# A change to a kernel

A Trainium2 kernel in Tile for eight cores. Each change is traced through the code before it is run; then its result is given, and at the end why.

## The inputs

From the reference program:

~~~python
D_MODEL = 1024
BATCH = 1
SEQ = 512
DEPTH = 2
N_MIXERS = 3
N_A = len(range(0, DEPTH, N_MIXERS))
N_B = len(range(1, DEPTH, N_MIXERS))
N_C = len(range(2, DEPTH, N_MIXERS))
N_SUBLAYERS = 3
N_MOD = 3
CONV_WIDTH = 31
N_HEADS = 16
HEAD_DIM = D_MODEL // N_HEADS
Q_BLOCK = 128
POOL_WINDOWS = (2, 4, 8, 16)
POOL_GROUPS = len(POOL_WINDOWS)
POOL_GROUP_DIM = D_MODEL // POOL_GROUPS
D_FF = ((8 * D_MODEL // 3 + 127) // 128) * 128
EPS = 1e-6
kernel_name = "hybrid_conv_stickbreak_pool_macaron"
_drawn_inputs = setup_float32
def setup_float32(seed: int = 0) -> dict:
    key = jax.random.key(0)
    ks = jax.random.split(key, 26)
    n = lambda k, shape, s: jax.random.normal(k, shape, jnp.float32) * s
    D, F, G = D_MODEL, D_FF, POOL_GROUP_DIM
    return {
        "x": n(ks[0], (BATCH, SEQ, D), 1.0),
        "c": n(ks[1], (BATCH, D), 1.0),
        "cond_w": n(ks[2], (D, D), D ** -0.5),
        "cond_b": n(ks[3], (D,), 0.02),
        "ada_w": n(ks[4], (DEPTH, D, N_SUBLAYERS * N_MOD * D), 0.1 * D ** -0.5),
        "ada_b": n(ks[5], (DEPTH, N_SUBLAYERS * N_MOD * D), 0.02),
        "norm_g": 1.0 + n(ks[6], (DEPTH, N_SUBLAYERS, D), 0.02),
        "ffn_w1": n(ks[7], (DEPTH, 2, D, F), D ** -0.5),
        "ffn_w3": n(ks[8], (DEPTH, 2, D, F), D ** -0.5),
        "ffn_w2": n(ks[9], (DEPTH, 2, F, D), F ** -0.5),
        "a_w_in": n(ks[10], (N_A, D, 2 * D), D ** -0.5),
        "a_b_in": n(ks[11], (N_A, 2 * D), 0.02),
        "a_dw": n(ks[12], (N_A, CONV_WIDTH, D), CONV_WIDTH ** -0.5),
        "a_dw_b": n(ks[13], (N_A, D), 0.02),
        "a_ln_g": 1.0 + n(ks[14], (N_A, D), 0.02),
        "a_ln_b": n(ks[15], (N_A, D), 0.02),
        "a_w_out": n(ks[16], (N_A, D, D), D ** -0.5),
        "a_b_out": n(ks[17], (N_A, D), 0.02),
        "b_w_qkv": n(ks[18], (N_B, D, 3 * D), D ** -0.5),
        "b_q_g": 1.0 + n(ks[19], (N_B, HEAD_DIM), 0.02),
        "b_k_g": 1.0 + n(ks[20], (N_B, HEAD_DIM), 0.02),
        "b_w_o": n(ks[21], (N_B, D, D), D ** -0.5),
        "p_w": n(ks[22], (N_C, POOL_GROUPS, G, G), G ** -0.5),
        "p_b": n(ks[23], (N_C, POOL_GROUPS, G), 0.02),
        "p_scale": 1.0 + n(ks[24], (N_C, D), 0.1),
    }
def setup_float32(seed=0):
    import zlib
    import numpy as np
    out = dict(_drawn_inputs(seed))
    spreads = {}
    factors = {'cond_b': 8.0,
     'a_b_in': 4.394,
     'a_ln_g': 4.194,
     'a_ln_b': 4.71,
     'a_b_out': 2.816,
     'b_q_g': 8.0,
     'b_k_g': 22.63}
    for name, (base, spread) in spreads.items():
        noise = np.random.default_rng([zlib.crc32(name.encode()), seed]).standard_normal(out[name].shape)
        drawn = base * np.exp(spread * noise) if base else spread * noise
        out[name] = __import__('jax').numpy.asarray(drawn.astype(out[name].dtype))
    for name, factor in factors.items():
        out[name] = (out[name] * factor).astype(out[name].dtype)
    return out
def setup_inputs():
    return {k: jnp.asarray(v).astype(jnp.bfloat16) for k, v in setup_float32(0).items()}
~~~

## The kernel

This version passes the check below.

~~~python
import concourse.bass as bass
import concourse.tile as tile
from concourse import mybir
BF = mybir.dt.bfloat16
F32 = mybir.dt.float32
I32 = mybir.dt.int32
AF = mybir.ActivationFunctionType
OP = mybir.AluOpType
AX8 = ("core_a", "core_b", "hbm")
GROUPS = [list(range(8))]
CHUNKS = [256, 256]
EPS = 1e-6
ET = mybir.EngineType
PSUM = bass.MemoryType.PSUM
def input_shard_spec():
    return {
        "cond_w": (None, AX8),
        "cond_b": (AX8,),
        "ada_w": (None, AX8, None),
        "ffn_w1": (None, None, None, AX8),
        "ffn_w3": (None, None, None, AX8),
        "ffn_w2": (None, None, AX8, None),
        "a_dw": (None, None, AX8),
        "a_dw_b": (None, AX8),
    }
def kernel(tc, ins, outs):
    nc = tc.nc
    out = outs[0]
    V, S, P, T_ = nc.vector, nc.scalar, nc.gpsimd, nc.tensor
    starts = [sum(CHUNKS[:i]) for i in range(len(CHUNKS))]
    NC = len(CHUNKS)
    TK = [n // 8 for n in CHUNKS]
    TO = [sum(TK[:i]) for i in range(NC)]
    SYNC = mybir.DependencyInfo(mybir.DependencyClass.Sync, mybir.DependencyReason.DATA)
    def bcl(ap, n):
        return ap.unsqueeze(len(ap.shape)).broadcast_to(list(ap.shape) + [n])
    def bcm(ap, n):
        return ap.unsqueeze(1).broadcast_to([ap.shape[0], n] + list(ap.shape[1:]))
    with (
        tc.tile_pool(name="wp", bufs=1) as wp,
        tc.tile_pool(name="fw", bufs=1) as fw,
        tc.tile_pool(name="hp", bufs=1) as hp,
        tc.tile_pool(name="rp", bufs=1) as rp,
        tc.tile_pool(name="tp", bufs=2) as tp,
        tc.tile_pool(name="sp", bufs=3) as sp,
        tc.tile_pool(name="adp", bufs=3) as adp,
        tc.tile_pool(name="g1", bufs=2, space=PSUM) as g1,
        tc.tile_pool(name="g2", bufs=4, space=PSUM) as g2,
        tc.tile_pool(name="sm", bufs=2, space=PSUM) as sm,
        tc.manual_schedule(engines={ET.PE, ET.Activation, ET.DVE, ET.SP}),
    ):
        st = {"clock": 0.0, "pe": None}
        def mm(*a, **k):
            i = T_.matmul(*a, **k)
            st["pe"] = i.ins
            st["clock"] += max(26.0, 0.5156 * a[2].free_size()) * 1e-3
            return i
        class Bulk(float):
            hold = False
        class Hold(Bulk):
            hold = True
        def run(threads):
            live = [[g, st["clock"], pr, None, False, True] for g, pr in threads]
            while live:
                pump()
                ok = [t for t in live if (t[3]() if t[3] else t[1] <= st["clock"] + 1e-6)]
                if not ok:
                    st["clock"] = min(t[1] for t in live if not t[3])
                    continue
                t = min(ok, key=lambda t: (t[4], t[5], t[2][0]))
                try:
                    d = next(t[0])
                    t[3] = d if callable(d) else None
                    t[4] = isinstance(d, Bulk)
                    t[5] = not (t[4] and d.hold)
                    t[1] = st["clock"] + (0 if callable(d) else d)
                except StopIteration:
                    live.remove(t)
        queue = []
        wd = []
        def load(dst, src, dep=None):
            i = nc.sync.dma_start(dst, src)
            if dep is not None:
                tc.add_manual_dep(i.ins, dep.name, SYNC, reason="pace")
            elif len(wd) >= 4:
                tc.add_manual_dep(i.ins, wd[-4].name, SYNC, reason="throttle")
            wd.append(i.ins)
        def pump(force=False):
            while queue and (force or queue[0][0] <= st["clock"]):
                _, fn = queue.pop(0)
                fn()
        r0 = wp.tile([9, 128], BF, name="r0")
        nc.scalar.dma_start(r0[0:8, :], ins["c"][0].rearrange("(a b) -> a b", b=128))
        nc.scalar.dma_start(r0[8:9, :], ins["cond_b"][:].unsqueeze(0))
        S.preload_act_table(AF.Silu)
        r3 = wp.tile([31, 128], BF, name="r3")
        nc.scalar.dma_start(r3[:, :], ins["a_dw"][0])
        condw = wp.tile([128, 8, 128], BF, name="condw")
        load(condw[:], ins["cond_w"][:, :].rearrange("(k p) f -> p k f", p=128))
        ada_sb = {}
        for l in range(2):
            for s in range(3):
                ada_sb[l, s] = adp.tile([128, 3072], BF, name=f"ada{l}{s}", tag="ada")
        def load_ada(l, s, a, b, dep=None):
            load(ada_sb[l, s][:, a:b], ins["ada_w"][l, :, s * 3072 + a: s * 3072 + b], dep)
        r1 = wp.tile([48, 128], BF, name="r1")
        rb = wp.tile([72, 2, 128], BF, name="rb")
        xn = tp.tile([128, 4, 1024], BF, name="xn", tag="at2", bufs=1)
        def load_x(i, j, dep=None):
            load(xn[:, i:j, :], ins["x"][0, i * 128:j * 128, :].rearrange("(i p) d -> p i d", p=128), dep)
        load_x(0, 1)
        load_x(1, 2)
        load_ada(0, 0, 0, 2048)
        i_ada = wd[-1]
        nc.sync.dma_start(rb[:], ins["ada_b"][:, :].rearrange("l (j p) -> j l p", p=128))
        nc.sync.dma_start(r1[:, :], ins["norm_g"][:, :, :].rearrange("l s (k p) -> (l s k) p", p=128))
        pid = nc.sync.partition_id()
        zer = wp.tile([128, 256], BF, name="zer")
        ident = wp.tile([128, 128], BF, name="ident")
        ones_m = wp.tile([128, 128], BF, name="ones_m")
        neg1 = wp.tile([128, 128], BF, name="neg1")
        ltri = wp.tile([128, 128], BF, name="ltri")
        one = wp.tile([128, 256], BF, name="one")
        msk = wp.tile([128, 2, 256], BF, name="msk")
        nmsk = wp.tile([128, 2, 256], BF, name="nmsk")
        ub = wp.tile([128, 32 + 512], BF, name="ub")
        P.memset(zer[:], 0.0)
        P.affine_select(ident[:], zer[:, 0:128], [[-1, 128]], OP.not_equal, 1.0, base=0, channel_multiplier=1)
        def more_constants():
            P.memset(ones_m[:], 1.0 / 1024.0)
            P.memset(ub[:, 0:32], 0.0)
            P.memset(neg1[:], -1.0)
            P.affine_select(ltri[:], neg1[:], [[-1, 128]], OP.is_gt, 0.0, base=0, channel_multiplier=1)
            P.memset(one[:], 1.0)
            for i in range(2):
                P.affine_select(msk[:, i, :], one[:], [[1, 256]], OP.is_gt, 0.0, base=-128 * i, channel_multiplier=-1)
                P.affine_select(nmsk[:, i, :], zer[:, 0:256], [[1, 256]], OP.is_gt, -1e30, base=-128 * i, channel_multiplier=-1)
        MS = [(0, 128), (128, 256), (256, 352)]
        wbuf = [(fw.tile([128, 2, 8, 352], BF, name=f"w13_{i}"), fw.tile([128, 3, 1024], BF, name=f"w2_{i}")) for i in range(2)]
        def ffn_pieces(l, s):
            w13, w2 = wbuf[s]
            r = []
            for i, nm in enumerate(("ffn_w1", "ffn_w3")):
                v = ins[nm][l, s].rearrange("(k p) f -> p k f", p=128)
                for a, b, k in [(0, 352, 0), (0, 352, 4)]:
                    e_ = k + 4
                    r.append(lambda dep, i=i, a=a, b=b, k=k, e_=e_, v=v: load(w13[:, i, k:e_, a:b], v[:, k:e_, a:b], dep))
            v = ins["ffn_w2"][l, s]
            r.append(lambda dep: load(w2[:, 0:2, :], v[0:256].rearrange("(m p) d -> p m d", p=128), dep))
            r.append(lambda dep: load(w2[0:96, 2, :], v[256:352], dep))
            return r
        f00 = ffn_pieces(0, 0)
        f00[0](None)
        f00[2](i_ada)
        for fn in (f00[1], f00[3], lambda d: load_x(2, 4, d), lambda d: load_ada(0, 0, 2048, 3072, d), f00[4], f00[5]):
            fn(wd[-2])
        xo = wp.tile([64, 1024], BF, name="xo")
        for c in range(NC):
            v = ins["x"][0, starts[c]:starts[c] + CHUNKS[c], :].rearrange("(r t) d -> r t d", t=TK[c])
            nc.sync.dma_start(xo[TO[c]:TO[c] + TK[c], :], v[bass.ds(pid, 1)].rearrange("r t d -> (r t) d"))
        r2 = wp.tile([29, 128], BF, name="r2")
        def small_loads():
            nc.sync.dma_start(r2[0:8, :], ins["a_ln_g"][0].rearrange("(a b) -> a b", b=128))
            nc.sync.dma_start(r2[8:16, :], ins["a_ln_b"][0].rearrange("(a b) -> a b", b=128))
            nc.sync.dma_start(r2[16:24, :], ins["a_b_out"][0].rearrange("(a b) -> a b", b=128))
            nc.sync.dma_start(r2[24:25, :], ins["a_dw_b"][:, :])
            nc.sync.dma_start(r2[25:27, :], ins["a_b_in"][0].rearrange("(w r p) -> r w p", w=2, r=8)[bass.ds(pid, 1)].rearrange("r w p -> (r w) p"))
            for h in range(2):
                nc.sync.dma_start(r2[27:28, h * 64:(h + 1) * 64], ins["b_q_g"][:, :])
                nc.sync.dma_start(r2[28:29, h * 64:(h + 1) * 64], ins["b_k_g"][:, :])
        win = wp.tile([128, 8, 2, 128], BF, name="win")
        wqkv = wp.tile([128, 8, 3, 128], BF, name="wqkv")
        wout = wp.tile([128, 8, 1024], BF, name="wout", tag="wout")
        wo_t = []
        def dyn(dst, src, nw, w):
            v = src.rearrange("(k p) (w r f) -> p k w r f", p=128, w=nw, r=8)
            nc.sync.dma_start(dst, v[:, :, w, bass.ds(pid, 1), :].rearrange("p k r f -> p k (r f)"))
        def wo_piece(k, dep):
            if not wo_t:
                wo_t.append(wp.tile([128, 8, 1024], BF, name="wo", tag="wout"))
            load(wo_t[0][:, k:k + 2, :], ins["b_w_o"][0, k * 128:(k + 2) * 128, :].rearrange("(k p) d -> p k d", p=128), dep)
        def plan():
            r = []
            def at(ts, fns):
                r.extend(zip(ts, fns))
            def adas(l, s):
                return [lambda a=a: load_ada(l, s, a, a + 1536, st["pe"]) for a in (0, 1536)]
            def ffns(l, s):
                return [lambda f=f: f(st["pe"]) for f in ffn_pieces(l, s)]
            at((1, 2), adas(0, 1))
            at((3,), [small_loads])
            at((5, 6.5), [lambda w=w: dyn(win[:, :, w, :], ins["a_w_in"][0], 2, w) for w in range(2)])
            at((8, 10), adas(0, 2))
            at((12, 14, 16, 18), [lambda k=k: load(wout[:, k:k + 2, :], ins["a_w_out"][0, k * 128:(k + 2) * 128, :].rearrange("(k p) d -> p k d", p=128), st["pe"]) for k in range(0, 8, 2)])
            at((20, 22, 24, 26, 28, 30), ffns(0, 1))
            at((32, 33.5), adas(1, 0))
            at((35, 37, 39, 41, 43, 45), ffns(1, 0))
            at((47, 49), adas(1, 1))
            at((51, 53), adas(1, 2))
            at((55, 57, 59), [lambda w=w: dyn(wqkv[:, :, w, :], ins["b_w_qkv"][0], 3, w) for w in range(3)])
            at((61, 63, 65, 67), [lambda k=k: wo_piece(k, st["pe"]) for k in range(0, 8, 2)])
            at((69, 71, 73, 75, 77, 79), ffns(1, 1))
            return r
        def allgather(dst, src, stream, pat="R p f -> S p R f"):
            with tc.collective(replica_groups=GROUPS, shared_outs=[dst], sems=1, stream=stream) as cc:
                (r,) = cc.sems
                inc = cc.remote_dma_broadcast_einops(dst, src, remote_sem=r, repeat=pat)
                cc.wait_inc(r, inc, acquire=[dst])
        def alltoall(dst, src, stream, pat="R p S f -> S p R f"):
            with tc.collective(replica_groups=GROUPS, shared_outs=[dst], sems=1, stream=stream) as cc:
                (r,) = cc.sems
                inc = cc.remote_dma_broadcast_einops(dst, src, remote_sem=r, rearrange=pat)
                cc.wait_inc(r, inc, acquire=[dst])
        def ex(n):
            return 1.0 + 0.0072 * n
        def transposed(rows, n, name):
            ps = sm.tile([128, 128], BF, name="ps_" + name, tag="sm")
            T_.transpose(ps[:, 0:n], rows, ident[0:n, 0:n])
            t = wp.tile([128, n], F32, name=name)
            (V.tensor_copy if name == "v0" else S.copy)(t[:], ps[:, 0:n])
            return t
        v0 = transposed(r0[:, :], 9, "v0")
        cT = wp.tile([128, 8], BF, name="cT")
        V.tensor_copy(cT[:], v0[:, 0:8])
        vdw = transposed(r3[:, :], 31, "vdw")
        V.tensor_scalar(vdw[:], vdw[:], 0.5, None, OP.mult)
        dg = tp.tile([128, 31, 128], BF, name="dg", tag="of", bufs=1)
        dgj = []
        def tap(n):
            for _ in range(n):
                if len(dgj) < 31:
                    j = len(dgj)
                    dgj.append(j)
                    V.tensor_scalar(dg[:, j, :], ident[:], vdw[:, j:j + 1], None, OP.mult)
        tap(16)
        ps = sm.tile([128, 1], F32, name="ps_e", tag="sm")
        for k in range(8):
            mm(ps[:], condw[:, k, :], cT[:, k:k + 1], start=k == 0, stop=k == 7)
        e = wp.tile([128, 1], BF, name="e")
        S.activation(e[:], ps[:], AF.Silu, bias=v0[:, 8:9])
        MOD = {}
        def ada_mm(cols, name):
            n = len(cols)
            ps = sm.tile([128, n], F32, name="ps_" + name, tag="sm")
            for col, (l, s, j) in enumerate(cols):
                mm(ps[:, col:col + 1], ada_sb[l, s][:, j * 128:(j + 1) * 128], e[:], start=True, stop=True)
            part = wp.tile([128, n], F32, name="pt_" + name)
            S.copy(part[:], ps[:])
            got = wp.tile([128, 8, n], F32, name="gt_" + name)
            allgather(got[:], part[:], "mod")
            return got
        def ada_red(got, l, s, j0, n, name):
            m = wp.tile([128, n], F32, name="md_" + name)
            V.tensor_reduce(m[:], got.rearrange("p r n -> p n r"), mybir.AxisListType.X, OP.add)
            V.tensor_add(m[:], m[:], vb[l][:, s * 24 + j0: s * 24 + j0 + n])
            return m
        def set_ss(l, s, m):
            gs = wp.tile([128, 8], F32, name=f"gs{l}{s}")
            V.scalar_tensor_tensor(gs[:], m[:, 8:16], 1.0, v1[:, (l * 3 + s) * 8:(l * 3 + s) * 8 + 8], OP.add, OP.mult)
            MOD[l, s, "sh"], MOD[l, s, "gs"] = m[:, 0:8], gs
        def set_gate(l, s, m):
            gt = wp.tile([128, 8], F32, name=f"gate{l}{s}")
            f = 1.0 if s == 1 else 0.5
            V.tensor_scalar(gt[:], m, f, f, OP.mult, OP.add)
            MOD[l, s, "gate"] = gt
        def newton(y, v):
            V.tensor_scalar(y.bitcast(I32), v.bitcast(I32), -0.5, 1597463007.0, OP.mult, OP.add)
            t = sp.tile(list(y.shape), F32, name="nt", tag="nt")
            u = sp.tile(list(y.shape), F32, name="nu", tag="nu")
            V.tensor_tensor(t[:], y, y, OP.mult)
            V.tensor_tensor(t[:], t[:], v, OP.mult)
            V.tensor_scalar(u[:], t[:], 0.37507803, -1.25126731, OP.mult, OP.add)
            V.tensor_tensor(u[:], u[:], t[:], OP.mult)
            V.scalar_tensor_tensor(y, u[:], 1.87619001, y, OP.add, OP.mult)
        ssx = wp.tile([128, 4], F32, name="ssx")
        rsx = wp.tile([128, 4], F32, name="rsx")
        xT = tp.tile([128, 4, 8, 128], BF, name="xT", tag="hc", bufs=1)
        def xsq(c):
            for i in range(starts[c] // 128, (starts[c] + CHUNKS[c]) // 128):
                j = tp.tile([128, 1024], BF, name="junk", tag="junk", bufs=1)
                S.activation(j[:], xn[:, i, :], AF.Square, accum_out=ssx[:, i:i + 1])
        def xscale(c):
            a, b = starts[c] // 128, (starts[c] + CHUNKS[c]) // 128
            V.tensor_scalar(ssx[:, a:b], ssx[:, a:b], 1.0 / 1024.0, EPS, OP.mult, OP.add)
            newton(rsx[:, a:b], ssx[:, a:b])
            for i in range(a, b):
                V.tensor_scalar(xn[:, i, :], xn[:, i, :], rsx[:, i:i + 1], None, OP.mult)
        def xtrans(c):
            r = []
            for i in range(starts[c] // 128, (starts[c] + CHUNKS[c]) // 128):
                ps = g2.tile([128, 8, 128], BF, name="ps_x", tag="g2")
                for k in range(8):
                    T_.transpose(ps[:, k, :], xn[:, i, k * 128:(k + 1) * 128], ident[:])
                r.append((i, ps))
            return r
        def xmod(r):
            sh, gs = MOD[0, 0, "sh"], MOD[0, 0, "gs"]
            for k in range(8):
                for i, ps in r:
                    o = xT[:, i, k, :]
                    if i % 2:
                        V.tensor_scalar(o, ps[:, k, :], gs[:, k:k + 1], sh[:, k:k + 1], OP.mult, OP.add)
                    else:
                        S.activation(o, ps[:, k, :], AF.Identity, scale=gs[:, k:k + 1], bias=sh[:, k:k + 1])
        xsq(0)
        g00 = ada_mm([(0, 0, j) for j in range(16)], "m00")
        xscale(0)
        vb = [transposed(rb[:, l, :], 72, f"vb{l}") for l in range(2)]
        v1 = transposed(r1[:, :], 48, "v1")
        xt0 = xtrans(0)
        set_ss(0, 0, ada_red(g00[:], 0, 0, 0, 16, "m00"))
        xmod(xt0)
        def xin(c):
            if c:
                yield 3.2
                xsq(c)
                xscale(c)
                yield 3.0
                r = xtrans(c)
                xmod(r)
                yield 2.0
        def h0(c):
            return lambda k: xT[:, starts[c] // 128:(starts[c] + CHUNKS[c]) // 128, k, :]
        def hk(hb):
            return lambda k: hb[:, :, k, :]
        xr = {}
        flag = set()
        st["clock"] = 0.0
        queue.extend(plan())
        SV = {}
        def at_clock(x):
            return max(0.0, x - st["clock"])
        def own_x():
            more_constants()
            for _ in range(5):
                yield 1.0
                tap(3)
            yield 1.5
            ps = sm.tile([128, 8, 64], BF, name="ps_xo", tag="sm")
            for k in range(8):
                T_.transpose(ps[:, k, :], xo[:, k * 128:(k + 1) * 128], ident[0:64, 0:64])
            for c in range(NC):
                xr[c] = wp.tile([128, 8, TK[c]], F32, name=f"xr{c}")
                S.copy(xr[c][:], ps[:, :, TO[c]:TO[c] + TK[c]])
        def taps():
            yield 8.0
            v2 = transposed(r2[:, :], 29, "v2")
            SV["v2"] = v2
            hbb = wp.tile([128, 1], F32, name="hbb")
            V.tensor_scalar(hbb[:], v2[:, 26:27], 0.5, None, OP.mult)
            SV["hbb"] = hbb
            qg = wp.tile([128, 1], F32, name="qg")
            V.tensor_scalar(qg[:], v2[:, 27:28], 0.125, None, OP.mult)
            SV["qg"] = qg
        def mods():
            yield 4.5
            g = ada_mm([(0, 0, j) for j in range(16, 24)], "m00g")
            yield 2.0
            set_gate(0, 0, ada_red(g[:], 0, 0, 16, 8, "m00g")[:])
            flag.add("gate00")
            for l, s, when in ((0, 1, 8.0), (0, 2, 16.0), (1, 0, 40.0), (1, 1, 54.0), (1, 2, 58.0)):
                yield at_clock(when)
                g = ada_mm([(l, s, j) for j in range(24)], f"m{l}{s}")
                yield 3.0
                m = ada_red(g[:], l, s, 0, 24, f"m{l}{s}")
                set_ss(l, s, m)
                set_gate(l, s, m[:, 16:24])
                if (l, s) == (0, 1):
                    gbo = wp.tile([128, 8], F32, name="gbo")
                    V.tensor_tensor(gbo[:], MOD[0, 1, "gate"][:], SV["v2"][:, 16:24], OP.mult)
                    SV["gbo"] = gbo
                flag.add(("mod", l, s))
        HB = {}
        def ffn(l, s, c, h):
            n, T = CHUNKS[c], TK[c]
            w13, w2 = wbuf[s]
            hid = tp.tile([128, 3, n], BF, name="hid", tag=f"hid{c}", bufs=1)
            for m, (a, b) in enumerate(MS):
                M = b - a
                ps = g1.tile([128, 2, n], F32, name="ps_g1", tag="g1")
                for i in range(2):
                    for k in range(8):
                        mm(ps[0:M, i, :], w13[:, i, k, a:b], h(k), start=k == 0, stop=k == 7)
                    if i == 0:
                        yield Hold(0)
                si = tp.tile([128, n], BF, name="si", tag=f"si{c}")
                S.activation(si[0:M, :], ps[0:M, 0, :], AF.Silu)
                V.tensor_tensor(hid[0:M, m, :], si[0:M, :], ps[0:M, 1, :], OP.mult)
                yield Bulk(0)
            if (l, s) == (0, 0):
                yield lambda: "gate00" in flag
            if (l, s) == (1, 1):
                yield lambda: "zheld" not in flag
            gate = MOD[l, 2 * s, "gate"]
            src = tp.tile([128, 8, 8, T], BF, name="rs_s", tag=f"rs_s{c}", bufs=1)
            cp = 512 // n
            na = 8 // cp
            def part(pt, d0, m):
                M = MS[m][1] - MS[m][0]
                for b in range(cp):
                    d = d0 + b
                    mm(pt[:, b, :], w2[0:M, m, d * 128:(d + 1) * 128], hid[0:M, m, :], start=m == 0 and b == 0, stop=m == 2, skip_group_check=True)
            def evict(pt, d0):
                for b in range(cp):
                    d = d0 + b
                    o = src[:, :, d, :]
                    i_ = pt[:, b, :].rearrange("p (r t) -> p r t", t=T)
                    if (d0 // cp) % 2:
                        V.tensor_scalar(o, i_, gate[:, d:d + 1], None, OP.mult)
                    else:
                        S.activation(o, i_, AF.Copy, scale=gate[:, d:d + 1])
            na2 = 2 if na >= 2 else na
            pts = [g2.tile([128, cp, n], F32, name="ps_g2", tag="g2") for _ in range(na2)]
            for m in range(2):
                for a in range(na2):
                    part(pts[a], a * cp, m)
            for a in range(na2):
                part(pts[a], a * cp, 2)
                evict(pts[a], a * cp)
            yield Bulk(0)
            for a in range(na2, na):
                pt = g2.tile([128, cp, n], F32, name="ps_g2", tag="g2")
                for m in range(3):
                    part(pt, a * cp, m)
                evict(pt, a * cp)
                yield Bulk(0)
            got = rp.tile([128, 8, 8 * T], BF, name="rs_d", tag=f"rs_d{c}", bufs=1)
            alltoall(got[:], src[:].rearrange("p r c t -> p r (c t)"), f"c{c}")
            yield 0.7 + ex(8 * T)
            ps = sm.tile([128, 8 * T], F32, name="ps_rs", tag="sm")
            for r in range(8):
                mm(ps[:], ident[:], got[:, r, :], start=r == 0, stop=r == 7)
            xv = xr[c][:].rearrange("p c t -> p (c t)")
            V.tensor_tensor(xv, xv, ps[:], OP.add)
        def rstd(ps, T):
            v = sp.tile([128, T], F32, name="nv", tag="nv")
            V.tensor_scalar(v[:], ps, EPS, None, OP.add)
            r = sp.tile([128, T], F32, name="nr", tag="nr")
            newton(r[:], v[:])
            return r
        def norm_ag(c, l, s, lat, pr):
            T = TK[c]
            sq = tp.tile([128, 8, T], BF, name="sq", tag=f"sq{c}", bufs=1)
            S.activation(sq[:], xr[c][:], AF.Square)
            if ("mod", l, s) not in flag and (l, s) != (0, 0):
                yield lambda: ("mod", l, s) in flag
            xg = tp.tile([128, 8, T], F32, name="xg", tag=f"xg{c}", bufs=1)
            V.tensor_tensor(xg[:], xr[c][:], bcl(MOD[l, s, "gs"][:], T), OP.mult)
            yield lat
            ps = sm.tile([128, T], F32, name="ps_st", tag="sm")
            for k in range(8):
                mm(ps[:], ones_m[:], sq[:, k, :], start=k == 0, stop=k == 7)
            r = rstd(ps[:], T)
            V.tensor_tensor(xg[:], xg[:], bcm(r[:], 8), OP.mult)
            hs = tp.tile([128, 8, T], BF, name="hs", tag=f"hs{c}", bufs=1)
            V.tensor_tensor(hs[:], xg[:], bcl(MOD[l, s, "sh"], T), OP.add)
            hb = hp.tile([128, 8, 8, T], BF, name="hb", tag=f"hb{c}", bufs=1)
            allgather(hb[:].rearrange("p r k t -> p r (k t)"), hs[:].rearrange("p k t -> p (k t)"), f"c{c}")
            HB[c] = hb
            pr[0] = (pr[0][0] + 1, c)
            yield Bulk(2.0 + ex(8 * T))
        def conv(c):
            n, T, t0 = CHUNKS[c], TK[c], starts[c]
            v2, hbb, gbo = SV["v2"], SV["hbb"], SV["gbo"]
            h = hk(HB[c])
            ps = g1.tile([128, 2, n], F32, name="ps_in", tag="g1")
            for i in (1, 0):
                for k in range(8):
                    mm(ps[:, i, :], win[:, k, i, :], h(k), start=k == 0, stop=k == 7)
                if i:
                    th = tp.tile([128, n], F32, name="th", tag="th")
                    S.activation(th[:], ps[:, 1, :], AF.Tanh, scale=0.5, bias=hbb[:])
                    yield Hold(0)
            au = tp.tile([128, n], F32, name="au", tag="au")
            V.tensor_scalar(au[:], ps[:, 0, :], v2[:, 25:26], None, OP.add)
            V.scalar_tensor_tensor(ub[:, 32 + t0:32 + t0 + n], th[:], 1.0, au[:], OP.add, OP.mult)
            flag.add(("u", c))
            V.tensor_tensor(xr[c][:], xr[c][:], bcl(gbo[:], T), OP.add)
            yield 1.3
            yield lambda: c == 0 or ("u", c - 1) in flag
            ps = g2.tile([128, n], F32, name="ps_cv", tag="g2")
            for j in range(31):
                mm(ps[:], dg[:, j, :], ub[:, 2 + t0 + j:2 + t0 + j + n], start=j == 0, stop=j == 30)
                if j % 8 == 7:
                    yield Hold(0)
            vs = tp.tile([128, 8, T], BF, name="vs", tag=f"vs{c}", bufs=1)
            S.activation(vs[:].rearrange("p r t -> p (r t)"), ps[:], AF.Identity, bias=v2[:, 24:25])
            vd = tp.tile([128, 8, T], BF, name="vd", tag=f"vd{c}", bufs=1)
            alltoall(vd[:], vs[:], f"c{c}")
            yield 0.7 + ex(T)
            ps = sm.tile([128, T], F32, name="ps_mu", tag="sm")
            for k in range(8):
                mm(ps[:], ones_m[:], vd[:, k, :], start=k == 0, stop=k == 7)
            mu = sp.tile([128, T], F32, name="mu", tag="mu")
            V.tensor_copy(mu[:], ps[:])
            vc = tp.tile([128, 8, T], F32, name="vc", tag=f"xg{c}", bufs=1)
            V.tensor_tensor(vc[:], vd[:], bcm(mu[:], 8), OP.subtract)
            sq = tp.tile([128, 8, T], BF, name="sq", tag=f"sq{c}", bufs=1)
            S.activation(sq[:], vc[:], AF.Square)
            V.tensor_tensor(vc[:], vc[:], bcl(v2[:, 0:8], T), OP.mult)
            yield 1.5
            ps = sm.tile([128, T], F32, name="ps_va", tag="sm")
            for k in range(8):
                mm(ps[:], ones_m[:], sq[:, k, :], start=k == 0, stop=k == 7)
            r = rstd(ps[:], T)
            V.tensor_tensor(vc[:], vc[:], bcm(r[:], 8), OP.mult)
            V.tensor_tensor(vc[:], vc[:], bcl(v2[:, 8:16], T), OP.add)
            sv = tp.tile([128, 8, T], BF, name="sv", tag=f"sv{c}", bufs=1)
            S.activation(sv[:], vc[:], AF.Silu)
            yield 2.6
            ps = g1.tile([128, 8, T], F32, name="ps_wo", tag="g1")
            for d in range(8):
                for k in range(8):
                    mm(ps[:, d, :], wout[:, k, d * 128:(d + 1) * 128], sv[:, k, :], start=k == 0, stop=k == 7)
            y = tp.tile([128, 8, T], F32, name="y", tag=f"y{c}", bufs=1)
            V.tensor_tensor(y[:], ps[:], bcl(MOD[0, 1, "gate"][:], T), OP.mult)
            V.tensor_tensor(xr[c][:], xr[c][:], y[:], OP.add)
        qT = wp.tile([128, 512], BF, name="qT")
        kT = wp.tile([128, 512], BF, name="kT")
        vv = wp.tile([128, 4, 128], BF, name="vv")
        def attn(c):
            n, T, t0 = CHUNKS[c], TK[c], starts[c]
            nt = n // 128
            v2, qg = SV["v2"], SV["qg"]
            hc = tp.tile([128, 8, n], BF, name="hc", tag="hc", bufs=1)
            hv, hb = hc[:].rearrange("p k (r t) -> p k r t", t=T), HB[c][:].rearrange("p r k t -> p k r t")
            V.tensor_copy(hv[:, :, 0:4, :], hb[:, :, 0:4, :])
            S.copy(hv[:, :, 4:8, :], hb[:, :, 4:8, :])
            yield 1.0
            ssq = sp.tile([128, nt, 4], F32, name="ssq", tag=f"ssq{c}", bufs=1)
            pss = []
            for i in range(nt):
                ti = t0 // 128 + i
                ps = g1.tile([128, 384], F32, name="ps_qkv", tag="g1")
                for k in range(8):
                    mm(ps[:], hc[:, k, i * 128:(i + 1) * 128], wqkv[:, k, :, :], start=k == 0, stop=k == 7)
                pss.append(ps)
                s2 = tp.tile([128, 256], F32, name="s2", tag="s2")
                S.activation(s2[:], ps[:, 0:256], AF.Square)
                V.tensor_reduce(ssq[:, i, :], s2[:].rearrange("p (g d) -> p g d", d=64), mybir.AxisListType.X, OP.add)
                S.copy(vv[:, ti, :], ps[:, 256:384])
                if i < nt - 1:
                    yield Hold(0)
            sv_ = ssq[:].rearrange("p a b -> p (a b)")
            V.tensor_scalar(sv_, sv_, 1.0 / 64.0, EPS, OP.mult, OP.add)
            rq = sp.tile([128, nt, 4], F32, name="rq", tag=f"rq{c}", bufs=1)
            newton(rq[:].rearrange("p a b -> p (a b)"), sv_)
            qns = []
            for i in range(nt):
                qn = tp.tile([128, 256], BF, name="qn", tag="qn")
                V.tensor_tensor(qn[:].rearrange("p (g d) -> p g d", d=64), pss[i][:, 0:256].rearrange("p (g d) -> p g d", d=64), bcl(rq[:, i, :], 64), OP.mult)
                qns.append(qn)
            yield 3.0
            for i in range(nt):
                ti = t0 // 128 + i
                pt = sm.tile([128, 256], BF, name="ps_qt", tag="sm")
                T_.transpose(pt[:, 0:128], qns[i][:, 0:128], ident[:])
                T_.transpose(pt[:, 128:256], qns[i][:, 128:256], ident[:])
                V.tensor_scalar(qT[:, ti * 128:(ti + 1) * 128], pt[:, 0:128], qg[:], None, OP.mult)
                V.tensor_scalar(kT[:, ti * 128:(ti + 1) * 128], pt[:, 128:256], v2[:, 28:29], None, OP.mult)
            flag.add(("kv", c))
            yield 0.8
            yield lambda: all(("kv", j) in flag and ("at", j) in flag for j in range(c))
            nb = (t0 + n) // 128
            per = 512 // n
            dk = t0 // 128
            zt = {}
            flag.add("zheld")
            for hh in range(2):
                pr = slice(hh * 64, hh * 64 + 64)
                for g in range(0, nb, per):
                    zt[hh, g // per] = g2.tile([128, per, n], F32, name="ps_z", tag="g2")
                for kb in range(nb):
                    mm(zt[hh, kb // per][:, kb % per, :], kT[pr, kb * 128:(kb + 1) * 128], qT[pr, t0:t0 + n], start=kb % per == 0, stop=True, skip_group_check=True)
            s32 = {}
            sbf = {}
            for hh in range(2):
                s32[hh] = tp.tile([128, nb, n], F32, name="s32", tag=f"s32{hh}", bufs=1)
                sbf[hh] = tp.tile([128, nb, n], BF, name="sbf", tag=f"sbf{hh}", bufs=1)
                for g in range(0, nb, per):
                    w = min(per, nb - g)
                    S.activation(s32[hh][:, g:g + w, :], zt[hh, g // per][:, 0:w, :], AF.Softplus)
                if dk:
                    P.tensor_copy(sbf[hh][:, 0:dk, :], s32[hh][:, 0:dk, :])
                V.tensor_tensor(sbf[hh][:, dk:nb, :], s32[hh][:, dk:nb, :], msk[:, 0:nt, 0:n], OP.mult)
            yield 2.5
            at = {}
            for hh in range(2):
                for kb in range(nb):
                    z = zt[hh, kb // per][:, kb % per, :]
                    for jb in range(kb, nb):
                        mm(z, ltri[:] if jb == kb else neg1[:], sbf[hh][:, jb, :], start=False, stop=True, skip_group_check=True)
                    if kb >= dk:
                        mm(z, ident[:], nmsk[:, kb - dk, 0:n], start=False, stop=True, skip_group_check=True)
                for g in range(0, nb, per):
                    w = min(per, nb - g)
                    V.tensor_tensor(s32[hh][:, g:g + w, :], zt[hh, g // per][:, 0:w, :], s32[hh][:, g:g + w, :], OP.subtract)
                at[hh] = tp.tile([128, nb, n], BF, name="at", tag=f"at{hh}", bufs=1)
                S.activation(at[hh][:], s32[hh][:], AF.Exp)
            flag.add(("at", c))
            flag.discard("zheld")
            yield 2.0
            po = g1.tile([128, n], F32, name="ps_o", tag="g1")
            for hh in range(2):
                for kb in range(nb):
                    mm(po[hh * 64:hh * 64 + 64, :], vv[:, kb, hh * 64:hh * 64 + 64], at[hh][:, kb, :], start=kb == 0, stop=kb == nb - 1)
            os_ = tp.tile([128, 8, T], BF, name="os", tag=f"vs{c}", bufs=1)
            V.tensor_copy(os_[:].rearrange("p r t -> p (r t)"), po[:])
            od = tp.tile([128, 8, T], BF, name="od", tag=f"vd{c}", bufs=1)
            alltoall(od[:], os_[:], f"c{c}")
            yield 0.7 + ex(T)
            ps = g1.tile([128, 8, T], F32, name="ps_wo", tag="g1")
            wo = wo_t[0]
            for d in range(8):
                for k in range(8):
                    mm(ps[:, d, :], wo[:, k, d * 128:(d + 1) * 128], od[:, k, :], start=k == 0, stop=k == 7)
            y = tp.tile([128, 8, T], F32, name="y", tag=f"y{c}", bufs=1)
            V.tensor_tensor(y[:], ps[:], bcl(MOD[1, 1, "gate"][:], T), OP.mult)
            V.tensor_tensor(xr[c][:], xr[c][:], y[:], OP.add)
        def chunk(c, pr):
            yield from xin(c)
            yield from ffn(0, 0, c, h0(c))
            yield from norm_ag(c, 0, 1, 1.0, pr)
            yield from conv(c)
            yield from norm_ag(c, 0, 2, 1.2, pr)
            yield from ffn(0, 1, c, hk(HB[c]))
            yield from norm_ag(c, 1, 0, 1.0, pr)
            yield from ffn(1, 0, c, hk(HB[c]))
            yield from norm_ag(c, 1, 1, 1.0, pr)
            yield from attn(c)
            yield from norm_ag(c, 1, 2, 1.2, pr)
            yield from ffn(1, 1, c, hk(HB[c]))
            T = TK[c]
            xb = tp.tile([128, 8, T], BF, name="xb", tag=f"xb{c}", bufs=1)
            V.tensor_copy(xb[:], xr[c][:])
            yield 2.0
            ps = sm.tile([T, 1024], BF, name="ps_f", tag="sm")
            for k in range(8):
                T_.transpose(ps[:, k * 128:(k + 1) * 128], xb[:, k, :], ident[:])
            xf = tp.tile([T, 1024], BF, name="xf", tag=f"xf{c}", bufs=1)
            S.copy(xf[:, 0:512], ps[:, 0:512])
            V.tensor_copy(xf[:, 512:1024], ps[:, 512:1024])
            of = tp.tile([T, 8, 1024], BF, name="of", tag="of", bufs=1)
            allgather(of[:], xf[:], f"c{c}")
            nc.sync.dma_start(out[0, starts[c]:starts[c] + CHUNKS[c], :].rearrange("(r t) d -> t r d", t=T), of[:])
        threads = []
        for c in range(NC):
            pr = [(0, c)]
            threads.append((chunk(c, pr), pr))
        threads += [(f(), [(-1, 0)]) for f in (own_x, taps, mods)]
        run(threads)
        pump(True)
~~~

## The check

Each version is built for the chip and then run in the instruction-level simulator with its race detector on. The run must end, and the outputs must be finite and agree with the reference within bounds. A version can fail by a data race, a semaphore race, a deadlock, NaN or inf, wrong values, a read of memory that it has not written, or a refusal by the build. The simulator fills memory that was never written with NaN and refuses most reads of bytes that still belong to an earlier tile. Tile gives a tile its slot at its first write; tiles of one tag take their slots in the order in which the code first writes them, while other ready work may be reordered; a deadlock over slots is found when the kernel is built.

## Change 1, to the kernel above

~~~diff
--- before.py
+++ after.py
@@ -8,7 +8,7 @@
 OP = mybir.AluOpType
 AX8 = ("core_a", "core_b", "hbm")
 GROUPS = [list(range(8))]
-CHUNKS = [256, 256]
+CHUNKS = [128, 128, 128, 128]
 EPS = 1e-6
 ET = mybir.EngineType
 PSUM = bass.MemoryType.PSUM
~~~

### Trace

1. The one hunk sets `CHUNKS` from `[256, 256]` to `[128, 128, 128, 128]`.
   - Derived values: `NC` = 4, `TK` = 16 each, `TO` = 0, 16, 32, 48, `starts` = 0, 128, 256, 384.
   - Touched: every per-chunk tag (`hid{c}`, `rs_s{c}`, `hb{c}`, `xg{c}`...), the streams `c0` to `c3`, the shared tags `g1` (2 banks), `g2` (4), `sm` (2), `hc`, `of`, and four chunk threads instead of two.

2. Shapes and indices. `xo[TO[c]:TO[c] + TK[c], :]` fills rows 0-16, 16-32, 32-48, 48-64, by DMA. `xsq` and `xtrans` take one 128-row block per chunk. In `conv`, chunk 3 reads `ub` from 2+384+j to 130+384+j; the last column is 543 of 544, and the 30 columns of history lie in chunk 2, covered by `("u", c - 1) in flag`. All in range.

3. Does the attention mask still fit? `nt` = 1, `dk` = c, `nb` = c+1. `msk[:, 0:nt, 0:n]` is the first triangle at base 0, and `kb - dk` is only 0. `per` = 4, so each head needs one z tile and two of the four `g2` slots. In each bank `start=kb % per == 0` holds only at kb = 0; later blocks find clear bits and overwrite, as the Trainium skill's PSUM page states. Closed.

4. FFN banks. `ps_g1` is 2*128*4 = 1024 bytes, one bank. The i=1 start clears bits only after the i=0 group is complete. `cp` = 4, `na` = 2, and `pts` takes two `g2` tiles of 2048 bytes. `start=m == 0 and b == 0` clears once per bank. Closed. SBUF per-chunk tiles halve while their number doubles, so growth is small.

5. Scheduling of the four threads. `run` picks by `(t[4], t[5], t[2][0])`: a thread whose last yield was neither `Bulk` nor `Hold` beats every `Hold`. Chunk 0's `xin` yields nothing, so it opens `ffn(0, 0, 0, ...)` at once. Chunks 1, 2 and 3 each run `yield 3.2`, `yield 3.0`, `yield 2.0`. Do these three stay in step?
   - At clock 3.2 or a little later all three are ready and plain. `xsq` and `xscale` call no `mm`, so the clock does not move between them, and all three get the same next time.
   - The next stage uses `T_.transpose` directly, not `mm`, so the clock again stands still. All three become ready together about 2.0 later.
   - A plain (-1,0) thread, such as `mods`, may go first; it moves the clock but does not separate them.

6. The step after `yield 2.0` enters `ffn` directly, with the thread still marked plain. Chunk 1 runs `ps = g1.tile([128, 2, n], ...)`, eight matmuls for i=0, then `yield Hold(0)`. It is now bulk. Chunks 2 and 3 are still plain and ready, and plain wins over `Hold`. So chunk 2 opens its own `g1` tile and yields `Hold(0)`; then chunk 3 does the same. Chunk 0 may also hold a half-written `g1` tile.

7. Can the third tile get a slot? `g1` has `bufs=2`. The tiles of chunks 1 and 2 are freed only after their i=1 matmuls, then `S.activation(si...)` and `V.tensor_tensor(hid..., ps[0:M, 1, :], ...)`. All of those are emitted after the resumption from `Hold`, hence after chunk 3's i=0 matmuls. `tc.manual_schedule(engines={ET.PE, ...})` names PE, so its instructions keep the written order. Chunk 3's first matmul therefore waits for a slot whose release needs matmuls queued behind it on PE. That is a cycle.
   - With two chunks only chunk 1 came through `xin` plain, so at most two such tiles were open, which just fits `bufs=2`.
   - Could the scheduler move the i=1 matmuls forward? The manual order on PE is what would have to be broken.

8. Could different ready times save it? The i=0 group advances the clock by 8*0.066 = 0.53, which only makes chunks 2 and 3 more ready. Each trip through `run` reselects with plain first, so no i=1 group intervenes. The finding stands.

9. Remaining places, briefly. `xtrans` evicts its `g2` tile in the same step through `xmod`, so `g2` is not exhausted. `hc` is first needed by `attn` long after `xT`, since a lower stage number has priority. The final `ps_f` is [16, 1024] in bf16, one bank. Whether the collectives accept four chunk streams plus `mod` is not visible here; nothing printed refuses it.

10. Weighing. Arithmetic, masks and bank use survive the finer split. The fault is three half-filled `g1` tiles on two slots in fixed PE order, and it follows on every run of this generator because the order is computed at build time. It is met before any output is made. The forecast is a slot deadlock found by the build.

Verdict before the run: it deadlocks (chance of passing: 5 in 100).

### Result

The version deadlocked.

~~~text
concourse.bass_interp.DeadlockException: Deadlock detected!
Tile ps_g1_655 (needed by I-656, InstMatmult from kernel.py::54) is waiting for a slot of tag 'g1' of pool 'g1' (bufs=2); all of that tag's slots are held by ps_g1_611, ps_g1_621.
If the tiles on a line above must be live at the same time, raise bufs= for their tag or give some of them another tag.
Core 0, ins I-657, InstMatmult from kernel.py::54 deadlocked waiting for instruction I-656, InstMatmult from kernel.py::54 to start in instruction I-657
Core 0, ins I-658, InstMatmult from kernel.py::54 deadlocked waiting for instruction I-657, InstMatmult from kernel.py::54 to start in instruction I-658
~~~

## Trying a fix

Steps 6 and 7 found this: `ps_g1_611` and `ps_g1_621` hold both slots of `g1` (`bufs=2`), and `ps_g1_655`, needed by I-656, is the third. `xin` must enter `ffn` as `Bulk`. Shared `hc` likewise stays open across `attn`'s `yield 1.0`, so it gets per-chunk slots.

~~~diff
--- before.py
+++ after.py
@@ -319,5 +319,5 @@
                 r = xtrans(c)
                 xmod(r)
-                yield 2.0
+                yield Bulk(2.0)
         def h0(c):
             return lambda k: xT[:, starts[c] // 128:(starts[c] + CHUNKS[c]) // 128, k, :]
@@ -523,5 +523,5 @@
             nt = n // 128
             v2, qg = SV["v2"], SV["qg"]
-            hc = tp.tile([128, 8, n], BF, name="hc", tag="hc", bufs=1)
+            hc = tp.tile([128, 8, n], BF, name="hc", tag=f"rs_s{c}", bufs=1)
             hv, hb = hc[:].rearrange("p k (r t) -> p k r t", t=T), HB[c][:].rearrange("p r k t -> p k r t")
             V.tensor_copy(hv[:, :, 0:4, :], hb[:, :, 0:4, :])
~~~

A `Bulk` entry runs only when no `Hold` thread is ready, so one half-filled `g1` tile stays open and the second slot serves plain steps that empty it at once. `hc` and `src` both take 2048 bytes per partition, so space is unchanged. The risks are several `ps_cv` tiles beside `zt` on four `g2` slots, `qn` with two slots for four chunks, and the load times in `plan`. A pass is somewhat more likely than not. Chance of passing: 66 in 100.

The patched version gave wrong values.

~~~text
AssertionError: relative error 8.070299e-02 > 2e-2
assert 0.08070298898206851 < 0.02
~~~

### A second try, on top of the first

The slot deadlock is gone; wrong values that it hid now show. The message names no tile, so this rests on a recount. `plan` emits `ffns(1, 1)` at clocks 69 to 79 into the same `wbuf[1]` that `ffn(0, 1)` reads, and a load emitted before a matmul feeds it the new weights. Each chunk's FFN costs 72 * 0.066 = 4.75, as before in total. But each `conv` still runs 64 `wout` matmuls at the 26 ns floor, now four times. From about 8.5, three FFNs (14), four convolutions (21), four FFNs (19) and some 8 of reductions, norms and mods end near 71. The last chunk thus likely reads layer 1 weights. The loads must follow every `ffn(0, 1)` and precede `ffn(1, 1)`; `ffns(1, 0)` at 35 follows `ffn(0, 0)`, done near 27.

~~~diff
--- before.py
+++ after.py
@@ -200,5 +200,5 @@
             at((55, 57, 59), [lambda w=w: dyn(wqkv[:, :, w, :], ins["b_w_qkv"][0], 3, w) for w in range(3)])
             at((61, 63, 65, 67), [lambda k=k: wo_piece(k, st["pe"]) for k in range(0, 8, 2)])
-            at((69, 71, 73, 75, 77, 79), ffns(1, 1))
+            at((82, 84, 86, 88, 90, 92), ffns(1, 1))
             return r
         def allgather(dst, src, stream, pat="R p f -> S p R f"):
~~~

The last `ffn(0, 1)` matmul should be emitted near 71, before 82. Four `ffn(1, 0)` runs of about 5 follow, then attention's delays and an exchange, so `ffn(1, 1)` should start near 100, after 92. These entries are the last of `queue`, so nothing is held behind them. The risk is an error in the hand count of the clock, or another source of wrong values, since the message names none. Chance of passing: 77 in 100.

The patched version passed the check.

The run confirms that both faults are gone under the check; nothing was run on a chip. Moving the loads orders them after their readers, at the price of less lead before `ffn(1, 1)`. The count near 71 is by hand, and no run tested the `hc` line alone, so its need is not proven. The times in `plan` remain tied to no reader; a gate on finished `ffn` stages would be safer there.

## Why change 1 failed

In `run`, the key `(t[4], t[5], t[2][0])` ranks a plain thread above one that yielded `Hold`, and PE keeps its written order under `tc.manual_schedule`. So the threads that can reach a `g1` tile plain and pause on it half-written, together with one that already holds such a tile, must not outnumber the two slots of `g1`. Before the change only chunk 1 came through that yield of `xin`.

The second rule is about `queue`. `pump` emits a load when the build-time clock passes its entry, whatever the threads have reached. A weight buffer that is reused gives each matmul the last load written before it in the code. The entry must therefore lie after the last old reader and before the first new one.

With two chunks the small `wout` matmuls, which cost the same for either size of `T`, were written half as often. Each of the entries from 69 then came after the last `ffn(0, 1)` matmul that reads the weights it overwrites.

That second cause comes from a count, and the passing run, where only the entries of `ffns(1, 1)` moved, bears it out.

On a chip. The build stops while the instructions are being ordered, so no program exists and nothing reaches a chip.

The trace in hindsight. Steps 5 to 7 reached the cause of the deadlock.

Step 6, "Chunk 0 may also hold a half-written `g1` tile", is false. Chunk 0 finished its six matmul groups by about 3.17 and was past its alltoall.

Step 4, "SBUF per-chunk tiles halve", is false for `xf`. It is `[T, 1024]` in BF, 2,048 bytes per partition at either T, so four tags take 8 KiB instead of 4.

Step 9 left open whether four chunk streams plus `mod` are accepted. The patched version keeps four chunks and passes, so the streams and the space both suffice.

The trace never compared the fixed times in `plan` with the longer schedule. Step 10 found that the arithmetic survives the split, yet the weights under it did not: the first try removed the deadlock and gave wrong values.

To carry over. When a change raises the number of cooperative threads that can pause with a half-written tile, count how many can open one before any resumes under the picker's priorities, and compare that with `bufs`. Check in particular the yield just before the first tile, since its kind decides whether a newcomer overtakes a paused holder. Then recount every load that is placed by a fixed clock against the last reader of the buffer it overwrites.
